# A change to a kernel

A Trainium2 kernel in raw Bass. Each change is traced through the code before it is run; then its result is given, and at the end why.

## The inputs

From the reference program:

~~~python
D_MODEL = 2048
BATCH = 1
SEQ = 512
DEPTH = 2
PLE_DIM = 256
HEAD_DIM = 128
NSA_HEADS = D_MODEL // 256
NSA_KV_GROUPS = 2
NSA_HPG = NSA_HEADS // NSA_KV_GROUPS
NSA_WIDTH = NSA_HEADS * HEAD_DIM
KV_W = NSA_KV_GROUPS * HEAD_DIM
CMP_LEN = 32
CMP_STRIDE = 16
SEL_BLOCK = 64
SEL_TOPK = 16
WINDOW = 512
Q_BLOCK = 128
HG_HEADS = D_MODEL // 256
HG_DK = 128
HG_DV = 128
HG_WIDTH = HG_HEADS * HG_DV
HG_CHUNK = 64
CONV_CH = D_MODEL
CONV_K = 31
N_EVEN = (DEPTH + 1) // 2
N_ODD = DEPTH // 2
DEEPNORM_ALPHA = (2.0 * DEPTH) ** 0.25
DEEPNORM_BETA = (8.0 * DEPTH) ** -0.25
LN_EPS = 1e-5
EVEN_SPLITS = (NSA_WIDTH, KV_W, KV_W, KV_W, KV_W, KV_W, KV_W, NSA_HEADS * 3, NSA_WIDTH,
               HG_HEADS * HG_DK, HG_HEADS * HG_DK, HG_WIDTH, HG_WIDTH)
EVEN_IN = sum(EVEN_SPLITS)
kernel_name = "hybrid_nsa_hgrn2_conformer_deepnorm"
_drawn_inputs = setup_inputs
def setup_inputs(seed: int = 0) -> dict:
    key = jax.random.key(seed)
    ks = jax.random.split(key, 24)
    def nrm(k, shape, scale):
        return jax.random.normal(k, shape, jnp.float32) * scale
    cw = CMP_LEN * HEAD_DIM
    return {
        'x': nrm(ks[0], (BATCH, SEQ, D_MODEL), 1.0),
        'p': nrm(ks[1], (DEPTH, BATCH, SEQ, PLE_DIM), 1.0),
        'ev_w_in': nrm(ks[2], (N_EVEN, D_MODEL, EVEN_IN), D_MODEL ** -0.5),
        'ev_cmp_pe_k': nrm(ks[3], (N_EVEN, CMP_LEN, HEAD_DIM), 0.1),
        'ev_cmp_w1_k': nrm(ks[4], (N_EVEN, cw, HEAD_DIM), cw ** -0.5),
        'ev_cmp_w2_k': nrm(ks[5], (N_EVEN, HEAD_DIM, HEAD_DIM), HEAD_DIM ** -0.5),
        'ev_cmp_pe_v': nrm(ks[6], (N_EVEN, CMP_LEN, HEAD_DIM), 0.1),
        'ev_cmp_w1_v': nrm(ks[7], (N_EVEN, cw, HEAD_DIM), cw ** -0.5),
        'ev_cmp_w2_v': nrm(ks[8], (N_EVEN, HEAD_DIM, HEAD_DIM), HEAD_DIM ** -0.5),
        'ev_hg_norm': 1.0 + nrm(ks[9], (N_EVEN, HG_WIDTH), 0.1),
        'hgrn_lb': nrm(ks[10], (N_EVEN, HG_HEADS * HG_DK), 1.0),
        'ev_w_out': nrm(ks[11], (N_EVEN, NSA_WIDTH + HG_WIDTH, D_MODEL),
                        (NSA_WIDTH + HG_WIDTH) ** -0.5 * DEEPNORM_BETA),
        'od_w_in': nrm(ks[12], (N_ODD, D_MODEL, 3 * CONV_CH), D_MODEL ** -0.5),
        'od_conv_w': nrm(ks[13], (N_ODD, CONV_K, CONV_CH), CONV_K ** -0.5),
        'od_conv_b': nrm(ks[14], (N_ODD, CONV_CH), 0.02),
        'od_ln_g': 1.0 + nrm(ks[15], (N_ODD, CONV_CH), 0.1),
        'od_ln_b': nrm(ks[16], (N_ODD, CONV_CH), 0.02),
        'od_w_out': nrm(ks[17], (N_ODD, CONV_CH, D_MODEL), CONV_CH ** -0.5 * DEEPNORM_BETA),
        'post_ln_g': 1.0 + nrm(ks[18], (DEPTH, D_MODEL), 0.1),
        'post_ln_b': nrm(ks[19], (DEPTH, D_MODEL), 0.02),
        'ple_w': nrm(ks[20], (DEPTH, PLE_DIM, D_MODEL), PLE_DIM ** -0.5),
        'ple_gate_w': nrm(ks[21], (DEPTH, D_MODEL, D_MODEL), D_MODEL ** -0.5),
    }
def setup_inputs(seed=0):
    import zlib
    import numpy as np
    out = dict(_drawn_inputs(seed))
    spreads = {}
    factors = {'ev_cmp_pe_k': 8.0,
     'ev_cmp_w1_k': 8.0,
     'ev_cmp_w2_k': 8.0,
     'ev_cmp_pe_v': 8.0,
     'ev_hg_norm': 4.736,
     'od_conv_b': 8.0,
     'od_ln_g': 3.973,
     'od_ln_b': 24.696}
    for name, (base, spread) in spreads.items():
        noise = np.random.default_rng([zlib.crc32(name.encode()), seed]).standard_normal(out[name].shape)
        drawn = base * np.exp(spread * noise) if base else spread * noise
        out[name] = __import__('jax').numpy.asarray(drawn.astype(out[name].dtype))
    for name, factor in factors.items():
        out[name] = (out[name] * factor).astype(out[name].dtype)
    return out
~~~

## The kernel

This version passes the check below. Parts that the changes do not touch are left out, as marked.

~~~python
import numpy as np
from contextlib import ExitStack
import concourse.bass as bass
from concourse import mybir
P = 128
T = 512
D = 2048
KC = D // P
NT = T // P
HEADS = 8
GROUPS = 2
HPG = HEADS // GROUPS
CMP_LEN, CMP_STRIDE = 32, 16
NCMP = T // CMP_STRIDE - 1
CONV_K = 31
PLE_K = 2
ALPHA = (2.0 * 2) ** 0.25
EPS = 1e-5
C_FIRST = 6
WARM_UP = 14
LAG = 6
NEG = -1e30
LN_FLOOR = 2.0 ** -63
W_KV = 0
W_HEAD = 13
W_PLE = ((61, 78), (143, 160))
W_OUT = (62, 144)
W_GATE = (79, 161)
W_CONV = 95
W_TILES = 177
G_PLE = ((61, 85), (157, 181))
G_OUT = (69, 165)
G_GATE = (93, 189)
G_CONV = 109
HALVES = (64, 32, 16, 8, 4, 2, 1)
LEVELS = 8
HALF = P // 2
MASKS = P + len(HALVES) * HALF
C_LNG = 0
C_LNB = C_LNG + 32
C_CG = C_LNB + 32
C_CB = C_CG + KC
C_CBIAS = C_CB + KC
C_CW = C_CBIAS + KC
C_NORM = C_CW + KC * CONV_K
C_LBRAW = C_NORM + HEADS
C_PE = C_LBRAW + HEADS
C_SLOPE = C_PE + 2 * CMP_LEN
C_SEEN = C_SLOPE + HEADS
C_ID = C_SEEN + 1
C_DIST = C_ID + P
C_DISTC = C_DIST + T
C_TILE = C_DISTC + NT * NCMP
NPAR = C_TILE + NT
def constants():
    t = np.arange(P)[:, None]
    slope = np.broadcast_to(2.0 ** (-8.0 * np.arange(1, HEADS + 1) / HEADS), (P, HEADS))
    seen = (t >= CMP_LEN - 1).astype(np.float32)
    x = np.arange(T)[None, :] - (T - P) - t
    dist = np.where(x <= 0, x, NEG)
    end = np.arange(NCMP) * CMP_STRIDE + CMP_LEN - 1
    tt = np.arange(NT)[None, :, None] * P + t[:, :, None]
# ... lines 63 to 67 left out
    s, u = np.arange(P)[:, None], np.arange(P)
    for e, half in enumerate(HALVES):
        second = u[u % (2 * half) >= half]
        masks[:, P + e * HALF:P + (e + 1) * HALF] = (s // (2 * half) == second // (2 * half)) & (s % (2 * half) < half)
    return cols, masks
LN_COUNTS = dict(
    half_summed=4, shift_done=1, shift_ready=1, sums_set=3, centred=16, c_summed=16, squared=16, sq_summed=16, mean_sum=1,
    var_sum=1, ln_step=6, var=1, ln_log=1, ln_guess=1, diag_d=1, diag_r=1, mean_spread=1, dev_spread=1, less_mean=16, normed=16)
class Idx:
    def __init__(self, base, mul=0, var=0):
        self.base, self.mul, self.var = base, mul, var
    def n(self, off=0):
        return self.var * self.mul + (self.base + off) if self.mul else self.base + off
    def half(self, off=0):
        return self.var * (self.mul // 2) + (self.base // 2 + off) if self.mul else self.base // 2 + off
    def plus(self, k):
        return Idx(self.base + k, self.mul, self.var)
    @property
    def slot(self):
        return self.base % 2
def wait(eng, sem, value):
    if not isinstance(value, int) or value > 0:
        eng.wait_ge(sem, value)
def build(nc, xT, wall, w1, w2, pT, par_in, masks_in, out):
    F = mybir.dt.float32
    R = mybir.dt.float32r
    U8 = mybir.dt.uint8
    ALU = mybir.AluOpType
    ACT = mybir.ActivationFunctionType
    ds = bass.ds
    x2_dram = nc.dram_tensor("x2_residual", [P, KC * T], F).ap()
    with ExitStack() as ctx:
        def sb(name, shape, dt=F):
            return ctx.enter_context(nc.sbuf_tensor(name, shape, dt))
        sems = {}
        def S(name):
            if name not in sems:
                sems[name] = ctx.enter_context(nc.semaphore(name))
            return sems[name]
# ... lines 107 to 111 left out
        Y = sb("Y", [P, KC * T])
        Z = sb("Z", [P, KC * T])
        tmp = sb("tmp", [P, 2688])
        par = sb("par", [P, NPAR])
        msk = sb("msk", [P, MASKS], U8)
        ones = sb("ones", [P, P])
# ... lines 118 to 120 left out
        kcT = sb("kcT", [P, GROUPS * NCMP])
        vc4 = sb("vc4", [P, GROUPS, P])
        gates = sb("gates", [P, 3 * HEADS, NT])
        mx = sb("mx", [P, 12])
# ... lines 125 to 129 left out
        lb = sb("lb", [P, 4, HEADS])
        ident = par[:, C_ID:C_ID + P]
        def pcol(c, j):
            return par[:, ds(j + c, 1)] if not isinstance(j, int) else par[:, c + j:c + j + 1]
        def chunk(buf, j):
            return buf[:, ds(j * T, T)] if not isinstance(j, int) else buf[:, j * T:(j + 1) * T]
        ksT, kwT, vs, vw = [[Z[:, (2 * n + g) * T:(2 * n + g + 1) * T] for g in range(GROUPS)] for n in range(4)]
        ZU = 8 * T
        prob = Z[:, ZU:ZU + 1280]
        qT = Z[:, ZU + 1280:ZU + 1792]
        ring = [Z[:, ZU + T * r:ZU + T * (r + 1)] for r in range(3)]
        pair = Z[:, ZU + 3 * T:ZU + 3 * T + T // 2]
        kp = Z[:, ZU:ZU + T]
        probT = Z[:, ZU + 1792:ZU + 3072]
        viT = Z[:, ZU + 1792:ZU + 1792 + T]
        kpT = Z[:, ZU + 1792 + T:ZU + 1792 + 2 * T]
        gg = Z[:, ZU + 3072:ZU + 3584]
        vi = gg
        kk = Z[:, ZU + 3584:ZU + 4096]
        blk = [Z[:, ZU + n * CMP_LEN * HALF:ZU + (n + 1) * CMP_LEN * HALF].rearrange("p (l n) -> p l n", l=CMP_LEN) for n in range(2)]
        sg = tmp[:, 0:T]
        osb = tmp[:, T:2 * T]
        qg = tmp[:, 2 * T:3 * T]
        sq_h = rst_h = qg
        qq = tmp[:, 3 * T:4 * T]
        state = tmp[:, 3 * T:3 * T + 3 * P]
        probcT = tmp[:, 4 * T:5 * T]
        AT = tmp[:, 4 * T:5 * T]
        probc = tmp[:, 5 * T:5 * T + P]
        probc31 = probc.rearrange("p (t n) -> p t n", t=NT)[:, :, 0:NCMP]
        nz_s = Y[:, 7 * T:8 * T]
        hz_s = Y[:, 15 * T:16 * T]
        p_raw0 = vT2 = tmp[:, 0:2 * T]
        gT = tmp[0:3 * HEADS, 2 * T:3 * T]
        gel_k = tmp[:, 3 * T:3 * T + GROUPS * NCMP]
        gel_v = tmp[:, 3 * T + 64:3 * T + 64 + GROUPS * P]
        w2_sb = tmp[:, 3 * T + 320:3 * T + 320 + 2 * P]
        hidden = [tmp[:, 4 * T + 64 + n * P:4 * T + 64 + (n + 1) * P] for n in range(2)]
        w1_sb = [Y[:, 4096 * n:4096 * (n + 1)] for n in range(2)]
        ln_sq = [tmp[:, 0:T], tmp[:, T:2 * T]]
        ln_shift = diag_d = tmp[:, 2 * T:3 * T]
        ln_sqs = tmp[:, 3 * T:4 * T]
        UW = T + CONV_K - 1
        ln_sum = diag_r = tmp[:, 2 * UW + 2 * T:2 * UW + 3 * T]
        U = [tmp[:, n * UW:(n + 1) * UW] for n in range(2)]
        conv_sg = tmp[:, 2 * UW:2 * UW + T]
        c_shift = c_diag_d = tmp[:, 2 * UW + T:2 * UW + 2 * T]
        c_sq = [Z[:, 12 * T:13 * T], Z[:, 13 * T:14 * T]]
        c_sqs = Z[:, 14 * T:15 * T]
        p_raw1 = Z[:, 14 * T:16 * T]
        POFF = (0, 128, 384, 768)
        TOFF = (0, 512, 1024, 896)
        def prob_of(ti):
            return prob[:, POFF[ti]:POFF[ti] + (ti + 1) * P]
        def pb(name):
            return ctx.enter_context(nc.psum_tensor(name, [P, T], F))
        G = [pb("G0"), pb("G1")]
        X = [pb("X0"), pb("X1"), pb("X2")]
        TB = [pb("T0"), pb("T1"), pb("T2")]
        O = X[0]
        LEVEL_AT = ((X[1], 0), (X[2], 0), (X[2], 256), (TB[2], 0), (X[0], 0), (X[0], 256), (X[1], 0), (X[1], 256))
        LEVEL_BANK_DONE = (1, 3, 3, 4, 6, 6, 8, 8)
        SCORES = ((3, X[0], 0), (2, X[1], 0), (0, X[1], 3 * P), (1, X[2], 0))
        def drained(g):
            return S(f"bank_free{g.slot}"), g.half(1)
        def frees(ins, g):
            ins.then_inc(S(f"bank_free{g.slot}"), 1)
        def landed(w):
            return S(f"w_landed{w.slot}"), w.half(1) * 16
        def after(name, n, steps):
            return S(name), steps + LN_COUNTS[name] * n
        def quarter(q):
            return slice(q * D // 4, (q + 1) * D // 4)
        def quarter_landed(n, q):
            return f"w_landed{n}" if q == 3 else f"w{n}_landed_{q}"
        def head_tile(h, k):
            return Idx(W_HEAD + 6 * h + k) if isinstance(h, int) else Idx(W_HEAD + k, 6, h)
        def before(w):
            return Idx(w.base - 6, w.mul, w.var)
# ... lines 209 to 224 left out
        def _(pool):
            pool.wait_ge(S("w_landed1"), 16)
            pool.dma_start(par[:, :], par_in).then_inc(S("par_landed"), 16)
            pool.dma_start(p_raw0, pT[0]).then_inc(S("p0_landed"), 16)
            pool.dma_start(w1_sb[0], w1[0]).then_inc(S("w1k_landed"), 16)
# ... lines 230 to 233 left out
            def residual(layer):
                for n in range(4):
                    pool.wait_ge(S(f"act_split{layer}"), 4 * (n + 1))
                    src = (xT, x2_dram)[layer][:, n * 4 * T:(n + 1) * 4 * T]
                    pool.dma_start(Y[:, n * 4 * T:(n + 1) * 4 * T], src).then_inc(S(f"res_landed{layer}_{n}"), 16)
            def x1_low(layer):
                for j in range(KC):
                    pool.wait_ge(S(f"x1_hi{layer}"), j + 1)
                    pool.tensor_tensor(a_lo[:, j, :], chunk(Y, j), a_hi[:, j, :].bitcast(F), ALU.subtract).then_inc(
                        S(f"x1_split{layer}"), 1)
            def store(layer):
                dst = (x2_dram, out)[layer]
                with pool.Fori(0, KC) as j:
                    pool.wait_ge(S(f"x_out{layer}"), j + 1)
                    pool.dma_start(chunk(dst, j), chunk(Y, j)).then_inc(S(f"stored{layer}"), 16)
# ... lines 249 to 253 left out
            def split(k, i=0):
                w = Idx(W_CONV + k, 0 if isinstance(i, int) else 10, i)
                pool.wait_ge(S("w_hi"), w.n(1))
                pool.wait_ge(S("w_split"), w.n())
                pool.tensor_tensor(w_lo[:, w.slot, :], w_raw[:, w.slot, :], w_hi[:, w.slot, :].bitcast(F),
                                   ALU.subtract).then_inc(S("w_split"), 1)
            def passed():
                pool.sem_inc(S("pool_passed"), 1)
            def sum_c(j):
                pool.wait_ge(S("conv_done"), j + 2)
                pool.wait_ge(S("first_summed"), j + 1)
                passed()
                pool.tensor_tensor(ln_sum, ln_sum, chunk(Y, j), ALU.add).then_inc(S("first_summed"), 1)
            def centre_c(c):
                pool.wait_ge(S("conv_done"), c + 2)
                passed()
                pool.tensor_tensor(chunk(Y, c), chunk(Y, c), c_shift, ALU.subtract).then_inc(S("centred"), 1)
                pool.wait_ge(*after("centred", 1, c + 1))
                pool.wait_ge(*after("c_summed", 1, c))
                passed()
                pool.tensor_tensor(ln_sum, ln_sum, chunk(Y, c), ALU.add).then_inc(S("c_summed"), 1)
                pool.wait_ge(*after("squared", 1, c + 1))
                pool.wait_ge(*after("sq_summed", 1, c))
                pool.tensor_tensor(c_sqs, c_sqs, c_sq[0], ALU.add).then_inc(S("sq_summed"), 1)
# ... lines 278 to 303 left out
        def _(pe):
            def mm(o, l, r, start=True, stop=True):
                return pe.matmul(o, l, r, start=start, stop=stop)
            def gemm(w, g):
                pe.wait_ge(S("w_split"), w.n(1))
                wait(pe, S(f"bank_free{g.slot}"), g.half())
                o = G[g.slot][:, :]
                for k in range(KC):
                    hi, lo = w_hi[:, w.slot, k * P:(k + 1) * P], w_lo[:, w.slot, k * P:(k + 1) * P]
                    mm(o, hi, a_hi[:, k, :], k == 0, False)
                    mm(o, hi, a_lo[:, k, :], False, False)
                    last = mm(o, lo, a_hi[:, k, :], False, k == KC - 1)
                last.then_inc(S("gemm_done"), 1)
            def gemm_pair(w, g, acts, between=None, quarters=False):
                for k in range(KC + LAG):
                    for n, kn in ((0, k), (1, k - LAG)):
# ... lines 320 to 324 left out
                        elif kn == 0:
                            pe.wait_ge(S("w_split"), wn.n(1))
                            pe.wait_ge(S(f"bank_free{gn.slot}"), gn.half())
                        if n == 0:
                            pe.wait_ge(S(acts), k + 1)
# ... lines 330 to 338 left out
            def gemms(w, g, n):
                with pe.Fori(0, n // 2) as i:
                    for k in range(2):
                        gemm(Idx(w + k, 2, i), Idx(g + k, 2, i))
            def ple_pack(layer, u, cs=range(8)):
                w = Idx(W_PLE[layer][u])
                for c in cs:
# ... lines 346 to 348 left out
                    g = Idx(G_PLE[layer][u] + c)
                    pe.wait_ge(S(f"bank_free{g.slot}"), g.half())
                    o = G[g.slot][:, :]
                    for k in range(PLE_K):
# ... lines 353 to 386 left out
            for n in range(4):
# ... lines 388 to 390 left out
                for m in range(NT):
                    at = slice(m * P, (m + 1) * P)
                    last = pe.transpose(TB[n % 2][:, at], vT2[:, (n % 2) * T + m * P:(n % 2) * T + (m + 1) * P], ident)
                last.then_inc(S("v_turned"), 1)
            def scores(g, keys, cmp_too, sem):
                for ti, bank, at in SCORES:
                    n = (ti + 1) * P
                    last = mm(bank[:, at:at + n], qT[:, ti * P:(ti + 1) * P], keys[g][:, 0:n])
                if cmp_too:
                    for ti in range(NT):
                        last = mm(X[2][:, 256 + 32 * ti:256 + 32 * ti + NCMP], qT[:, ti * P:(ti + 1) * P],
                                  kcT[:, g * NCMP:(g + 1) * NCMP])
                last.then_inc(S(sem), 1)
            def turn_probs(cmp_too, sem):
                if cmp_too:
                    pe.transpose(TB[2][:, 256:384], probc, ident)
                for ti in range(NT):
                    for mj in range(ti + 1):
                        at = TOFF[mj] + (ti - mj) * P
                        last = pe.transpose(TB[at // T][:, at % T:at % T + P], prob_of(ti)[:, mj * P:(mj + 1) * P], ident)
                last.then_inc(S(sem), 1)
            def values(v, g, start, stop):
                for mj in range(NT):
                    n = T - mj * P
                    last = mm(O[:, mj * P:T], v[g][:, mj * P:(mj + 1) * P], probT[:, TOFF[mj]:TOFF[mj] + n],
                              start and mj == 0, stop and mj == NT - 1)
                return last
            def level(h, l):
                bank, at = LEVEL_AT[l]
                for c in range(NT):
                    cs = slice(c * P, (c + 1) * P)
                    if l == 0:
                        last = mm(bank[:, cs], kk[:, cs], qq[:, cs])
                        continue
                    e = l - 1
                    half = HALVES[e]
                    if c == 0:
                        pe.wait_ge(S("level_ready"), h * 7 + l)
                    if half > 1:
                        keys = ring[e % 3][:, cs]
                        queries = keys.rearrange("p (b n) -> p b n", n=2 * half)[:, :, half:2 * half]
                    else:
                        keys, queries = kk[:, cs], pair[:, c * HALF:(c + 1) * HALF]
                    last = mm(bank[:, at + c * HALF:at + (c + 1) * HALF], keys, queries)
                last.then_inc(S("level_done"), 1)
            def state_sums(h):
                pe.wait_ge(S("kp_ready"), h)
                pe.wait_ge(S("vi_ready"), h)
                for c in range(NT - 1):
                    at = slice(c * P, (c + 1) * P)
                    last = mm(TB[2][:, at], kp[:, at], vi[:, at])
                last.then_inc(S("sums_done"), 1)
            def hgrn_out(h):
                pe.wait_ge(S("level_copied"), h * LEVELS)
                pe.wait_ge(S("state_ready"), h)
                for c in range(NT):
                    at = slice(c * P, (c + 1) * P)
                    last = mm(TB[0][:, at], vi[:, at], AT[:, at], True, c == 0)
                    if c:
                        last = mm(TB[0][:, at], state[:, (c - 1) * P:c * P], qg[:, at], False, True)
                last.then_inc(S("o_done"), 1)
            def head(h, g, first=False):
                w = [head_tile(h, k) for k in range(6)]
                gemm(w[0], w[0])
                if first:
                    pe.wait_ge(*drained(Idx(12)))
                    for m in range(NT):
                        last = pe.transpose(TB[2][:, 256 + 24 * m:280 + 24 * m], gT[:, m * P:(m + 1) * P],
                                            par[0:24, C_ID:C_ID + 24])
                    last.then_inc(S("gates_turned"), 1)
                else:
                    state_sums(h)
                gemm(w[1], w[1])
                if first:
                    pe.wait_ge(S("v_ready"), 4)
                    pe.wait_ge(S("cmp_ready"), 2)
                else:
                    hgrn_out(h)
                pe.wait_ge(*drained(w[0]))
                scores(g, ksT, True, "scores_s")
                gemm(w[2], w[2])
                pe.wait_ge(S("logits"), h * 12 + 8)
                scores(g, kwT, False, "scores_w")
                pe.wait_ge(S("probs"), h * 9 + 5)
                if not first:
                    pe.wait_ge(S("o_copied"), h)
                turn_probs(True, "turned_s")
                gemm(w[3], w[3])
                pe.wait_ge(S("probT_a"), h * 2 + 1)
                pe.wait_ge(S("probT_v"), h * 5 + 3)
                pe.wait_ge(S("probs"), h * 9 + 9)
                values(vs, g, True, False)
                mm(O[:, :], vc4[:, g, :], probcT, False, False)
                turn_probs(False, "turned_w")
                if not first:
                    pe.wait_ge(S("sq_ready"), h)
                    mm(X[1][:, :], ones[:, :], sq_h).then_inc(S("ms_done"), 1)
                gemm(w[4], w[4])
                pe.wait_ge(S("probT_a"), h * 2 + 2)
                pe.wait_ge(S("probT_v"), h * 5 + 5)
                values(vw, g, False, True).then_inc(S("attn_done"), 1)
                if not first:
                    pe.wait_ge(S("ms_ready"), h)
                pe.wait_ge(S("k_ready"), h + 1)
                pe.wait_ge(*drained(w[3]))
                for l in range(4):
                    level(h, l)
                gemm(w[5], w[5])
                pe.wait_ge(*drained(w[4]))
                for c in range(NT):
                    at = slice(c * P, (c + 1) * P)
                    last = pe.transpose(TB[0][:, at], viT[:, at], ident)
                last.then_inc(S("vi_turned"), 1)
                pe.wait_ge(S("kpT_ready"), h + 1)
                for c in range(NT):
                    at = slice(c * P, (c + 1) * P)
                    last = pe.transpose(TB[1][:, at], kpT[:, at], ident)
                last.then_inc(S("kp_turned"), 1)
                pe.wait_ge(S("y_attn"), h + 1)
                pe.wait_ge(S("level_copied"), h * LEVELS + 1)
                for l in range(4, LEVELS):
                    level(h, l)
# ... lines 513 to 522 left out
            def last_square():
                pe.wait_ge(S("sq_ready"), HEADS)
                mm(X[1][:, :], ones[:, :], sq_h).then_inc(S("ms_done"), 1)
            def to_tokens(bank, src):
                for m in range(NT):
                    last = mm(bank[:, m:m + 1], src[:, m * P:(m + 1) * P], ones[:, 0:1])
                return last
            def shift(sem, n):
                pe.wait_ge(sem, n)
                mm(X[0][:, :], ones[:, :], ln_sum).then_inc(S("shift_done"), 1)
            def token_mean(n):
                pe.wait_ge(*after("shift_ready", n, 1))
                pe.wait_ge(*after("c_summed", n, KC))
                to_tokens(X[0], ln_sum).then_inc(S("mean_sum"), 1)
            def token_var(n, sqs):
                pe.wait_ge(*after("sq_summed", n, KC))
                to_tokens(TB[2], sqs).then_inc(S("var_sum"), 1)
            def spread_mean(n, diag):
                pe.wait_ge(*after("diag_d", n, 1))
                mm(X[1][:, :], ones[:, :], diag).then_inc(S("mean_spread"), 1)
            def spread_dev(n):
                pe.wait_ge(*after("diag_r", n, 1))
                mm(X[2][:, :], ones[:, :], diag_r).then_inc(S("dev_spread"), 1)
# ... lines 546 to 580 left out
        def _(act):
            f = act.activation
            def split(w):
                act.wait_ge(*landed(w))
                if w.mul or w.base >= 2:
                    act.wait_ge(S("gemm_done"), w.n(-1))
                f(w_hi[:, w.slot, :], w_raw[:, w.slot, :], ACT.Copy).then_inc(S("w_hi"), 1)
            def high(j, sem):
                f(a_hi[:, j, :], chunk(Y, j), ACT.Copy).then_inc(S(sem), 1)
            def split_quarter(n, q):
                act.wait_ge(S(quarter_landed(n, q)), 16)
                f(w_hi[:, n, quarter(q)], w_raw[:, n, quarter(q)], ACT.Copy).then_inc(S("w_hi" if q == 3 else "quarter_hi"), 1)
# ... lines 593 to 598 left out
            for i in range(1, 13):
# ... lines 600 to 620 left out
                if i == 7:
# ... lines 622 to 625 left out
                    for g in range(GROUPS):
                        dst = gel_v[:, g * P:(g + 1) * P].rearrange("p (t n) -> p t n", t=NT)[:, :, 0:NCMP]
                        f(dst, src[:, g:g + 1, :].broadcast_to([P, NT, NCMP]), ACT.Gelu_apprx_tanh).then_inc(S("gelu_done"), 1)
            def prev_hz(h, hz):
                act.wait_ge(S("gemm_done"), hz.n(1))
                f(sg, G[hz.slot][:, :], ACT.Sigmoid).then_inc(S("sg_hz"), 1)
                act.wait_ge(S("vi_turned"), h)
                act.wait_ge(S("decay_q"), h)
                f(vi, TB[0][:, :], ACT.Copy).then_inc(S("vi_ready"), 1)
            def prev_square(h):
                act.wait_ge(S("o_done"), h)
                f(sq_h, TB[0][:, :], ACT.Square).then_inc(S("sq_ready"), 1)
                f(osb, TB[0][:, :], ACT.Copy).then_inc(S("o_copied"), 1)
            def prev_rms(h):
                act.wait_ge(S("ms_ready"), h)
                f(rst_h, rst_h, ACT.Ln).then_inc(S("rms_log"), 1)
                act.wait_ge(S("rms_log"), h)
                f(rst_h, rst_h, ACT.Exp, scale=-0.5).then_inc(S("rms_inv"), 1)
            def head(h, first=False):
                w = [head_tile(h, k) for k in range(7)]
                def exps(tiles, o):
                    for ti in tiles:
                        f(prob_of(ti), prob_of(ti), ACT.Exp, bias=nmx[:, o + ti:o + ti + 1],
                          accum_out=rsum[:, o + ti:o + ti + 1]).then_inc(S("exps"), 1)
                def decay(e):
                    act.wait_ge(S("gap"), h * 13 + min(2 * e + 2, 13))
                    buf = ring[e % 3] if e < 6 else pair
                    f(buf, buf, ACT.Exp).then_inc(S("decay"), 1)
# ... lines 654 to 675 left out
                for ti in range(NT):
                    f(probc31[:, ti, :], probc31[:, ti, :], ACT.Exp, bias=nmx[:, 4 + ti:5 + ti],
                      accum_out=rsum[:, 4 + ti:5 + ti]).then_inc(S("exps"), 1)
                split(w[4])
                act.wait_ge(S("gemm_done"), w[2].n(1))
# ... lines 681 to 713 left out
            def ple_out(layer, u, c):
                g = Idx(G_PLE[layer][u] + c)
                if c == 7:
                    act.wait_ge(S("gemm_done"), W_PLE[layer][u] + 1)
                else:
                    act.wait_ge(S("ple_done"), 14 * layer + 7 * u + c + 1)
                frees(f(chunk(Z, 8 * u + c), G[g.slot][:, :], ACT.Copy), g)
# ... lines 721 to 729 left out
            def square(n, c, dst, used):
                act.wait_ge(*after("centred", n, c + 1))
                if used is not None:
                    act.wait_ge(*after("sq_summed", n, used))
                f(dst, chunk(Y, c), ACT.Square).then_inc(S("squared"), 1)
            def deviation(n):
                var, dev = stat[:, 2 * NT:3 * NT], stat[:, 3 * NT:4 * NT]
                act.wait_ge(*after("var", n, 1))
                f(dev, var, ACT.Ln).then_inc(S("ln_log"), 1)
                act.wait_ge(*after("ln_log", n, 1))
                f(dev, dev, ACT.Exp, scale=-0.5).then_inc(S("ln_guess"), 1)
# ... lines 741 to 764 left out
                def x1_high(j):
                    act.wait_ge(S("x1_ready"), layer * KC + j + 1)
                    high(j, f"x1_hi{layer}")
# ... lines 768 to 781 left out
                def gate(w, g, n_out):
                    act.wait_ge(S("gemm_done"), w.n(1))
                    wait(act, S(f"x_out{layer}"), n_out)
                    frees(f(ln_sq[g.slot], G[g.slot][:, :], ACT.Sigmoid), g)
# ... lines 786 to 811 left out
            def c_tile(k, i=0):
                mul = 0 if isinstance(i, int) else 10
                return Idx(W_CONV + k, mul, i), Idx(G_CONV + k, mul, i)
            def silu_z(k, j, i=0):
                w, g = c_tile(k, i)
                act.wait_ge(S("gemm_done"), w.n(1))
                frees(f(chunk(Z, j), G[g.slot][:, :], ACT.Silu), g)
            def gate_b(k, a, i):
                w, g = c_tile(k, i)
                act.wait_ge(S("gemm_done"), w.n(1))
                act.wait_ge(*drained(c_tile(a, i)[1]))
                frees(f(conv_sg, G[g.slot][:, :], ACT.Sigmoid), g)
            def conv_slots(i, squares):
                for k in range(10):
                    split(c_tile(k + 2, i)[0])
                    if k in (0, 2, 5, 7):
                        gate_b(k, k - (2 if k in (0, 5) else 1), i)
                    if k in (4, 9):
                        silu_z(k, i * 2 + k // 5, i)
                    if squares and k >= 3:
                        square(1, i * 7 + (k - 17), c_sq[0], i * 7 + (k - 17))
# ... lines 833 to 868 left out
        def _(dve):
            tt, ts, stt = dve.tensor_tensor, dve.tensor_scalar, dve.scalar_tensor_tensor
            def split(w):
                dve.wait_ge(S("w_hi"), w.n(1))
                tt(w_lo[:, w.slot, :], w_raw[:, w.slot, :], w_hi[:, w.slot, :].bitcast(F), ALU.subtract).then_inc(S("w_split"), 1)
            def low(j, src, hi_sem, sem, n=None):
                dve.wait_ge(S(hi_sem), j + 1)
                tt(a_lo[:, j, :], src, a_hi[:, j, :].bitcast(F), ALU.subtract).then_inc(S(sem), 1)
            def p_low(raw, n):
                dve.wait_ge(S("p_hi"), n)
                tt(p_lo[:, :, :].rearrange("p k t -> p (k t)"), raw,
                   p_hi[:, :, :].rearrange("p k t -> p (k t)").bitcast(F), ALU.subtract).then_inc(S("p_split"), 1)
            def wait_alone(*waits):
                for sem, value in waits:
                    dve.wait_ge(S(sem), value)
                if not isinstance(value, int):
                    dve.sem_inc(S("passed"), 1)
            def value_tile(n):
                dve.wait_ge(S("v_turned"), n + 1)
                dve.tensor_copy((vs + vw)[n], TB[n % 2][:, :]).then_inc(S("v_ready"), 1)
# ... lines 889 to 891 left out
            def split_quarter(n, q):
                dve.wait_ge(*((S("w_hi"), n + 1) if q == 3 else (S("quarter_hi"), 2 * q + n + 1)))
                tt(w_lo[:, n, quarter(q)], w_raw[:, n, quarter(q)], w_hi[:, n, quarter(q)].bitcast(F), ALU.subtract).then_inc(
                    S("w_split" if q == 3 else "quarter_split"), 1)
# ... lines 896 to 900 left out
            for i in range(1, 13):
# ... lines 902 to 907 left out
                if t.base < 4:
# ... lines 909 to 912 left out
                    if g == 0:
                        dve.memset(blk[n][:, :, GROUPS * NCMP:HALF], 0.0).then_inc(S("cmp_pads"), 1)
                    src = G[t.slot][:, :].rearrange("p (n l) -> p l n", l=CMP_STRIDE)
                    for half in range(2):
# ... lines 917 to 932 left out
                if i == 8:
                    dve.wait_ge(S("cmp_done"), 1)
                    dve.tensor_copy(kcT[:, :], X[2][:, 0:GROUPS * NCMP]).then_inc(S("cmp_ready"), 1)
                    dve.tensor_copy(vc4[:, :, :].rearrange("p g d -> p (g d)"), TB[2][:, 0:GROUPS * P]).then_inc(S("cmp_ready"), 1)
                if 10 <= i:
                    value_tile(i - 10)
            def prev_hz(h, hz):
                dve.wait_ge(S("kp_turned"), h)
                dve.tensor_copy(kp, TB[1][:, :]).then_inc(S("kp_ready"), 1)
                dve.wait_ge(S("sg_hz"), h)
                frees(tt(hz_s, G[hz.slot][:, :], sg, ALU.mult), hz)
            def prev_state(h):
                dve.wait_ge(S("sums_done"), h)
                dve.tensor_copy(state[:, 0:P], TB[2][:, 0:P]).then_inc(S("state_step"), 1)
                dve.wait_ge(S("state_step"), h * 2 - 1)
                stt(state[:, P:2 * P], state[:, 0:P], eglast[:, 1:2], TB[2][:, P:2 * P], op0=ALU.mult, op1=ALU.add).then_inc(
                    S("state_step"), 1)
                dve.wait_ge(S("state_step"), h * 2)
                stt(state[:, 2 * P:3 * P], state[:, P:2 * P], eglast[:, 2:3], TB[2][:, 2 * P:3 * P], op0=ALU.mult,
                    op1=ALU.add).then_inc(S("state_ready"), 1)
            def prev_ms(h):
                dve.wait_ge(S("ms_done"), h)
                ts(rst_h, X[1][:, :], 1.0 / P, EPS, ALU.mult, ALU.add).then_inc(S("ms_ready"), 1)
            def prev_y(h):
                dve.wait_ge(S("rms_inv"), h)
                tt(osb, osb, rst_h, ALU.mult).then_inc(S("o_normed"), 1)
                dve.wait_ge(S("o_normed"), h)
                stt(chunk(Y, h + (HEADS - 1)), osb, pcol(C_NORM - 1, h), hz_s, op0=ALU.mult, op1=ALU.mult).then_inc(S("y_hgrn"), 1)
            def head(h, first=False):
                w = [head_tile(h, k) for k in range(7)]
                def logits(tiles, branch):
                    for ti, bank, at in SCORES:
                        n = (ti + 1) * P
                        m = 4 * branch + ti
                        dve.tensor_tensor_reduce(out=prob_of(ti), in0=bias[:, T - n:T], in1=bank[:, at:at + n], scale=1.0,
                                                 scalar=-3e38, op0=ALU.add, op1=ALU.max, accum_out=mx[:, m:m + 1]).then_inc(
                                                     S("logits"), 1)
                def normalise(branch_cols, n_exps, n_norms):
                    lo, hi = branch_cols[0][0], branch_cols[-1][0] + 4
                    dve.wait_ge(S("exps"), h * 12 + n_exps)
                    dve.reciprocal(rg[:, lo:hi], rsum[:, lo:hi]).then_inc(S("norms"), 1)
                    dve.wait_ge(S("norms"), h * 5 + n_norms)
                    for c, b in branch_cols:
                        gcol = gates[:, ds(h * 3 + b, 1), :].rearrange("p a t -> p (a t)") if not first else gates[:, b, :]
                        tt(rg[:, c:c + 4], rg[:, c:c + 4], gcol, ALU.mult).then_inc(S("norms"), 1)
                    dve.wait_ge(S("norms"), h * 5 + n_norms + len(branch_cols))
                def halves(e, buf):
                    v = buf.rearrange("p (b n) -> p b n", n=2 * HALVES[e])
                    return v[:, :, 0:HALVES[e]], v[:, :, HALVES[e]:2 * HALVES[e]]
                def gap(e):
                    if e == 6:
                        g1, g2 = halves(e, gg)
                        tt(pair.unsqueeze(2), g2, g1, ALU.subtract).then_inc(S("gap"), 1)
                        return
                    g1, g2 = halves(e, gg)
                    r1, r2 = halves(e, ring[e % 3])
                    ref = g1[:, :, HALVES[e] - 1:HALVES[e]].broadcast_to(list(g1.shape))
                    tt(r1, ref, g1, ALU.subtract).then_inc(S("gap"), 1)
                    tt(r2, g2, ref, ALU.subtract).then_inc(S("gap"), 1)
                def gate_level(e):
                    dve.wait_ge(S("decay"), h * 7 + (e + 1))
                    if e == 6:
                        tt(pair.unsqueeze(2), pair.unsqueeze(2), halves(e, qq)[1], ALU.mult).then_inc(S("level_ready"), 1)
                        return
                    r1, r2 = halves(e, ring[e % 3])
                    k1, _ = halves(e, kk)
                    _, q2 = halves(e, qq)
                    tt(r1, r1, k1, ALU.mult).then_inc(S("level_k"), 1)
                    tt(r2, r2, q2, ALU.mult).then_inc(S("level_ready"), 1)
                def take_level(l):
                    if l:
                        wait_alone(("level_copied", h * LEVELS + l), ("level_done", h * LEVELS + LEVEL_BANK_DONE[l]))
                    else:
                        dve.wait_ge(S("level_done"), h * LEVELS + 1)
                    bank, at = LEVEL_AT[l]
                    n = P if l == 0 else HALF
                    half = P if l == 0 else HALVES[l - 1]
                    src = bank[:, at:at + NT * n].rearrange("p (c b n) -> p c b n", c=NT, n=half)
                    m0 = 0 if l == 0 else P + (l - 1) * HALF
                    m = msk[:, m0:m0 + n].rearrange("p (a b n) -> p a b n", a=1, n=half).broadcast_to([P, NT, n // half, half])
                    if l == 0:
                        dst = AT.rearrange("p (c b n) -> p c b n", c=NT, n=half)
                        tt(dst, src, m, ALU.mult).then_inc(S("level_copied"), 1)
                    else:
                        dst = AT.rearrange("p (c b n) -> p c b n", c=NT, n=2 * half)[:, :, :, half:2 * half]
                        dve.copy_predicated(dst, m, src).then_inc(S("level_copied"), 1)
                split(w[1])
                if first:
                    value_tile(3)
                else:
                    prev_hz(h, before(w[5]))
                split(w[2])
                if first:
                    dve.wait_ge(S("gates_turned"), 1)
                    dve.tensor_copy(gates[:, :, :], TB[2][:, 256:256 + 24 * NT].rearrange("p (t b) -> p b t", t=NT)).then_inc(
                        S("gates_step"), 1)
                    dve.wait_ge(S("gates_step"), 1)
                    gc = gates[:, :, :].rearrange("p (h b) t -> p h b t", b=3)[:, :, 0, 0]
                    ts(gc, gc, pcol(C_SEEN, 0), None, ALU.mult).then_inc(S("gates_step"), 1)
# ... lines 1032 to 1034 left out
                slope = pcol(C_SLOPE, h)
                ts(bias[:, 0:T], par[:, C_DIST:C_DIST + T], slope, None, ALU.mult).then_inc(S("bias_ready"), 1)
                ts(bias[:, T:], par[:, C_DISTC:C_DISTC + NT * NCMP], slope, None, ALU.mult).then_inc(S("bias_ready"), 1)
                split(w[3])
                dve.wait_ge(S("sg_nz"), h + 1)
                frees(tt(nz_s, G[w[1].slot][:, :], sg, ALU.mult), w[1])
                wait_alone(("scores_s", h + 1), ("bias_ready", h * 2 + 2))
                logits(range(NT), 0)
                for ti in range(NT):
                    dve.tensor_tensor_reduce(out=probc31[:, ti, :], in0=bias[:, T + ti * NCMP:T + (ti + 1) * NCMP],
                                             in1=X[2][:, 256 + 32 * ti:256 + 32 * ti + NCMP], scale=1.0, scalar=-3e38,
                                             op0=ALU.add, op1=ALU.max, accum_out=mx[:, 4 + ti:5 + ti]).then_inc(S("logits"), 1)
                dve.wait_ge(S("logits"), h * 12 + 8)
                ts(nmx[:, 0:8], mx[:, 0:8], -1.0, None, ALU.mult).then_inc(S("neg_max"), 1)
                normalise(((0, 1), (4, 0)), 8, 1)
                for ti in range(NT):
                    ts(prob_of(ti), prob_of(ti), rg[:, ti:ti + 1], None, ALU.mult).then_inc(S("probs"), 1)
                tt(probc31, probc31, rg[:, 4:8].unsqueeze(2).broadcast_to([P, NT, NCMP]), ALU.mult).then_inc(S("probs"), 1)
                split(w[4])
                wait_alone(("scores_w", h + 1), ("turned_s", h + 1))
                logits(range(NT), 2)
                dve.wait_ge(S("logits"), h * 12 + 12)
                ts(nmx[:, 8:12], mx[:, 8:12], -1.0, None, ALU.mult).then_inc(S("neg_max"), 1)
                lbh, omlb = lb[:, 2, :], lb[:, 3, :]
                lbh, omlb = (lbh[:, 0:1], omlb[:, 0:1]) if first else (lbh[:, ds(h, 1)], omlb[:, ds(h, 1)])
                dve.wait_ge(*drained(w[2]))
                ts(sg, sg, omlb, lbh, ALU.mult, ALU.add).then_inc(S("f_step"), 1)
                dve.wait_ge(S("f_step"), h + 1)
                ts(sg, sg, LN_FLOOR, None, ALU.max).then_inc(S("f_ready"), 1)
                ts(kk, kk, omlb, None, ALU.mult).then_inc(S("k_ready"), 1)
                dve.tensor_copy(probT[:, T:2 * T], TB[1][:, :]).then_inc(S("probT_v"), 1)
                dve.tensor_copy(probT[:, 2 * T:2 * T + 256], TB[2][:, 0:256]).then_inc(S("probT_v"), 1)
                tt(probcT.rearrange("p (c t) -> p c t", c=NT), TB[2][:, 256:384].unsqueeze(1).broadcast_to([P, NT, P]),
                   par[:, C_TILE:C_TILE + NT].unsqueeze(2).broadcast_to([P, NT, P]), ALU.mult).then_inc(S("probT_v"), 1)
                normalise(((8, 2),), 12, 4)
                for ti in range(NT):
                    ts(prob_of(ti), prob_of(ti), rg[:, 8 + ti:9 + ti], None, ALU.mult).then_inc(S("probs"), 1)
                dve.wait_ge(S("logf"), h + 1)
                for c in range(NT):
                    at = gg[:, c * P:(c + 1) * P]
                    dve.tensor_tensor_scan(at, ones[:, :], at, 0.0, ALU.mult, ALU.add).then_inc(S("scan"), 1)
                split(w[5])
                dve.wait_ge(S("turned_w"), h + 1)
                dve.tensor_copy(probT[:, T:2 * T], TB[1][:, :]).then_inc(S("probT_v"), 1)
                dve.tensor_copy(probT[:, 2 * T:2 * T + 256], TB[2][:, 0:256]).then_inc(S("probT_v"), 1)
                if not first:
                    prev_ms(h)
                dve.wait_ge(S("scan"), h * 4 + 4)
                for e in range(3):
                    gap(e)
                dve.wait_ge(S("sg_hq"), h + 1)
                frees(tt(qq, G[w[3].slot][:, :], sg, ALU.mult), w[3])
                dve.wait_ge(S("k_ready"), h + 1)
                dve.wait_ge(*drained(w[3]))
                for e in range(3):
# ... lines 1090 to 1095 left out
                g4 = gg.rearrange("p (c t) -> p c t", c=NT)
                tt(kpT.rearrange("p (c t) -> p c t", c=NT), g4[:, :, P - 1:P].broadcast_to([P, NT, P]), g4,
                   ALU.subtract).then_inc(S("gap_k"), 1)
                dve.wait_ge(S("level_done"), h * LEVELS + 4)
# ... lines 1100 to 1126 left out
            def centre(n, c):
                tt(chunk(Y, c), chunk(Y, c), c_shift if n == 1 else ln_shift, ALU.subtract).then_inc(S("centred"), 1)
            def add_last(n, c, sqs, sq):
                dve.wait_ge(*after("centred", n, c + 1))
                dve.wait_ge(*after("c_summed", n, c))
                tt(ln_sum, ln_sum, chunk(Y, c), ALU.add).then_inc(S("c_summed"), 1)
                dve.wait_ge(*after("squared", n, c + 1))
                dve.wait_ge(*after("sq_summed", n, c))
                tt(sqs, sqs, sq, ALU.add).then_inc(S("sq_summed"), 1)
            def statistics(n, diag_of_mean, between=None):
                mean, off, var, dev, rr = [stat[:, k * NT:(k + 1) * NT] for k in range(5)]
                def spread(dst, src):
                    return tt(dst.rearrange("p (c t) -> p c t", c=NT), ident.unsqueeze(1).broadcast_to([P, NT, P]),
                              src.unsqueeze(2).broadcast_to([P, NT, P]), ALU.mult)
# ... lines 1141 to 1163 left out
            def minus_mean(j):
                tt(chunk(Y, j), chunk(Y, j), X[1][:, :], ALU.subtract).then_inc(S("less_mean"), 1)
            def over_deviation(n, j):
                dve.wait_ge(*after("less_mean", n, j + 1))
                tt(chunk(Y, j), chunk(Y, j), X[2][:, :], ALU.mult).then_inc(S("normed"), 1)
# ... lines 1169 to 1171 left out
                def out_chunk(w, g, j):
                    dve.wait_ge(S("gemm_done"), w.n(1))
                    frees(stt(chunk(Y, j), chunk(Y, j), ALPHA, G[g.slot][:, :], op0=ALU.mult, op1=ALU.add), g)
# ... lines 1175 to 1233 left out
                def gate(g, j, n_gate):
                    dve.wait_ge(*drained(g))
                    tt(ln_sq[g.slot], ln_sq[g.slot], chunk(Z, j), ALU.mult).then_inc(S("ple_gated"), 1)
                    dve.wait_ge(S("ple_gated"), n_gate)
                    tt(chunk(Y, j), chunk(Y, j), ln_sq[g.slot], ALU.add).then_inc(S(f"x_out{layer}"), 1)
# ... lines 1239 to 1263 left out
            EVEN, ODD = TB[0][:, :], TB[1][:, :]
            def conv(j, k, i, u):
# ... lines 1266 to 1270 left out
                for n in range(CONV_K):
                    src, acc = U[u][:, n:n + T], (EVEN, ODD)[n % 2]
                    cw = par[:, ds(j * CONV_K + (C_CW + n), 1)]
                    if n == 0:
                        dve.wait_ge(S("conv_done"), j + 1)
                        ts(acc, src, cw, pcol(C_CBIAS, j), ALU.mult, ALU.add).then_inc(S("tap"), 1)
                    elif n == 1:
                        ts(acc, src, cw, None, ALU.mult).then_inc(S("tap"), 1)
                    else:
                        dve.wait_ge(S("tap"), j * CONV_K + (n - 1))
                        stt(acc, src, cw, acc, op0=ALU.mult, op1=ALU.add).then_inc(S("tap"), 1)
                dve.wait_ge(S("tap"), j * CONV_K + CONV_K)
                dve.tensor_copy(chunk(Y, j), ODD).then_inc(S("odd_copied"), 1)
# ... lines 1284 to 1297 left out
            def gate_c(j):
                dve.wait_ge(S("silu_c"), j + 1)
                if j >= 12:
                    dve.wait_ge(*drained(Idx(G_CONV + 32 + j)))
                tt(chunk(Y, j), chunk(Y, j), chunk(Z, j), ALU.mult).then_inc(S("gated"), 1)
# ... lines 1303 to 1322 left out
def chunks(a):
    return np.ascontiguousarray(a.reshape(-1, P, a.shape[-1]).transpose(1, 0, 2)).reshape(P, -1)
def tiles(w):
    n = w.shape[1] // P
    return w.reshape(KC, P, n, P).transpose(2, 1, 0, 3).reshape(n, P, D)
def kernel(x, p, ev_w_in, ev_cmp_pe_k, ev_cmp_w1_k, ev_cmp_w2_k, ev_cmp_pe_v, ev_cmp_w1_v, ev_cmp_w2_v, ev_hg_norm,
# ... lines 1329 to 1333 left out
    at, parts = 0, {}
# ... lines 1335 to 1341 left out
    def ple(layer):
        w = np.asarray(ple_w)[layer].reshape(PLE_K, P, 2, 8, P)
        return w.transpose(2, 1, 3, 0, 4).reshape(2, P, D)
# ... lines 1345 to 1352 left out
    def vec(v):
        return np.asarray(v).reshape(-1, P).T
    cols, masks = constants()
    taps = np.asarray(od_conv_w)[0].reshape(CONV_K, KC, P).transpose(2, 1, 0).reshape(P, -1)
    par = np.concatenate([vec(post_ln_g), vec(post_ln_b), vec(od_ln_g), vec(od_ln_b), vec(od_conv_b), taps,
                          vec(ev_hg_norm), vec(hgrn_lb), np.asarray(ev_cmp_pe_k)[0].T, np.asarray(ev_cmp_pe_v)[0].T, cols], axis=1)
    def w1(w):
        return np.asarray(w)[0].reshape(CMP_LEN, P, P).transpose(1, 0, 2).reshape(P, -1)
# ... lines 1361 to 1371 left out
    args = [nc.dram_tensor(n, v.shape, mybir.dt.from_np(v.dtype), kind="ExternalInput").ap() for n, v in arrays.items()]
    out = nc.dram_tensor("out", (P, KC * T), mybir.dt.float32, kind="ExternalOutput").ap()
# ... lines 1374 to 1378 left out
~~~

## The check

Each version is built for the chip and then run in the instruction-level simulator with its race detector on. The run must end, and the outputs must be finite and agree with the reference within bounds. A version can fail by a data race, a semaphore race, a deadlock, NaN or inf, wrong values, a read of memory that it has not written, or a refusal by the build. The simulator fills memory that was never written with NaN and refuses most reads of bytes that still belong to an earlier tile. The race detector takes semaphore waits and drains, with what follows from them, as order. Queue order serves between TensorE's matmuls and transposes, except in the row-tile case below; on another engine it does not order a compute instruction's write after an earlier compute instruction's read, whatever the distance. It also counts as data races, when nothing orders them, two engines on one PSUM bank and 32-partition quadrant, reads included; two matmuls from different row tiles of one tiling mode into one bank and quadrant; and two Pool instructions in which different Q7 cores both read or both write the same 16 partitions, the cores being counted from each operand's start partition. A wait on an engine's compute instruction covers its earlier compute instructions. Most reads of SBUF or PSUM bytes last written under another tensor's name are refused, padding included.

## Change 1, to the kernel above

~~~diff
--- before.py
+++ after.py
@@ -153,7 +153,7 @@
         sq_h = rst_h = qg
         qq = tmp[:, 3 * T:4 * T]
         state = tmp[:, 3 * T:3 * T + 3 * P]
-        probcT = tmp[:, 4 * T:5 * T]
+        probcT = tmp[:, 4 * T:4 * T + P]
         AT = tmp[:, 4 * T:5 * T]
         probc = tmp[:, 5 * T:5 * T + P]
         probc31 = probc.rearrange("p (t n) -> p t n", t=NT)[:, :, 0:NCMP]
@@ -480,7 +480,9 @@
                 pe.wait_ge(S("probT_v"), h * 5 + 3)
                 pe.wait_ge(S("probs"), h * 9 + 9)
                 values(vs, g, True, False)
-                mm(O[:, :], vc4[:, g, :], probcT, False, False)
+                for ti in range(NT):
+                    rows = slice(32 * ti, 32 * ti + 32)
+                    mm(O[:, ti * P:(ti + 1) * P], vc4[rows, g, :], probcT[rows, :], False, False)
                 turn_probs(False, "turned_w")
                 if not first:
                     pe.wait_ge(S("sq_ready"), h)
@@ -1064,8 +1066,7 @@
                 ts(kk, kk, omlb, None, ALU.mult).then_inc(S("k_ready"), 1)
                 dve.tensor_copy(probT[:, T:2 * T], TB[1][:, :]).then_inc(S("probT_v"), 1)
                 dve.tensor_copy(probT[:, 2 * T:2 * T + 256], TB[2][:, 0:256]).then_inc(S("probT_v"), 1)
-                tt(probcT.rearrange("p (c t) -> p c t", c=NT), TB[2][:, 256:384].unsqueeze(1).broadcast_to([P, NT, P]),
-                   par[:, C_TILE:C_TILE + NT].unsqueeze(2).broadcast_to([P, NT, P]), ALU.mult).then_inc(S("probT_v"), 1)
+                dve.tensor_copy(probcT, TB[2][:, 256:384]).then_inc(S("probT_v"), 1)
                 normalise(((8, 2),), 12, 4)
                 for ti in range(NT):
                     ts(prob_of(ti), prob_of(ti), rg[:, 8 + ti:9 + ti], None, ALU.mult).then_inc(S("probs"), 1)
~~~

### Trace

1. Hunks in order.
   - Hunk 1: `probcT` becomes `tmp[:, 4 * T:4 * T + P]`, that is 128 columns instead of 512. It still lies on the start of `AT`.
   - Hunk 2: in `head` on the PE, one matmul `mm(O[:, :], vc4[:, g, :], probcT, ...)` becomes four. For ti = 0..3 the operands are rows 32·ti to 32·ti+31 of `vc4` and `probcT`, and the output is `O[:, ti*128:(ti+1)*128]`. `O` is `X[0]`, one PSUM bank.
   - Hunk 3: in `head` on the DVE, the masked broadcast multiply into `probcT` becomes `dve.tensor_copy(probcT, TB[2][:, 256:384])`, still incrementing `probT_v` once.

2. Hunk 1, bytes. `probcT` now covers tmp columns 2048..2175, and `AT` covers 2048..2559. Does anything rely on columns 2176..2559 having been filled by the old `probcT`? `take_level(0)` writes with n = P and `dst = AT.rearrange("p (c b n) -> p c b n", c=NT, n=half)`, which is 4 × 128 = 512 columns. The later levels use `copy_predicated` onto that. `AT` is therefore fully written under the name `tmp` before `hgrn_out` reads it.

3. Hunk 3, producer and legality. `turn_probs(True, "turned_s")` issues `pe.transpose(TB[2][:, 256:384], probc, ident)`, 128 × 128 fp32. The DVE copy reads one PSUM input and writes SBUF, which is a legal placement, and the shapes are both [128, 128]. The DVE waited earlier with `wait_alone(("scores_w", h + 1), ("turned_s", h + 1))`, so the transpose has completed. The increments of `probT_v` in this stretch remain three (two copies of `probT`, one of `probcT`), and two more follow after `turned_w`: 5 per head. The PE wait `h * 5 + 3` still covers the copy.

4. Hunks 2 and 3, values. Does the row slice pick the same terms? `probc31` is `(t n)` with t = 4 and 31 of 32 columns, so row 32t+n of the transposed block is tile t's compressed probability n. `gel_v` is filled by the same `(p (t n))` broadcast over t, which gives `vc4` four row copies of the compressed values. Previously `C_TILE` selected the row block by tile; now rows 32·ti..32·ti+31 do it directly. The constant's exact definition and the pad clearing are in omitted lines of `constants` and elsewhere. The visible layout agrees with the new sum.

5. Hunk 2, accumulation. `values(vs, g, True, False)` starts with `start and mj == 0`, whose output is `O[:, 0:512]`, so every column's bit is set on all four quadrants. The four new matmuls have start False, and they add. Each output has 128 columns, starting at 0, 128, 256 and 384: inside the bank. Operand start partitions are 0, 32, 64 and 96 on both sides and equal for each pair. The Trainium skill's TensorE page names those as the row tile positions. No refusal follows.

6. Hunk 2, order among the four. The stationary operand for ti = 0 is `vc4[0:32, g, :]`, K = 32 and M = 128: row tile 0. For ti = 1 it is `vc4[32:64, g, :]`, row tile 32; then 64 and 96. All four have the same tiling mode, 32 rows by 128 columns. Each output spans 128 partitions, so it touches all four quadrants of `X[0]`. Do the disjoint columns keep them apart? The bank and quadrants are identical, and the Trainium skill's PSUM page says that two TensorE writes from different row tiles of one tiling mode into one bank and quadrant raise the collision, at four or more fp32 columns per matmul. Here there are 128 columns.

7. Does any wait stand between them? The loop body is `rows = slice(32 * ti, 32 * ti + 32)` followed by `mm(O[:, ti * P:(ti + 1) * P], ...)`. There is no `wait_ge` and no `then_inc`. Queue order does not serve across row tiles under the check, and `mm` with stop False adds no synchronisation. So ti = 0 against ti = 1 is already unordered, in the first head, on every schedule. The same holds for 1 against 2 and 2 against 3.

8. Neighbours. `values(vs, ...)` before and the later `values(vw, ...)` use full 128-row operands, a different tiling mode. The following `turn_probs(False, "turned_w")` writes `TB` banks, not `X[0]`. `X[1]` is taken by the sum-of-squares matmul. Nothing there changes the finding, and no wait cycle is added or removed.

9. Weighing: layout, counts, initialisation and accumulation bits close. The certain fault is the four row-tile matmuls into `X[0]` with nothing between them, met in head 0. The expected outcome is a reported data race on that PSUM bank.

Verdict before the run: it fails with a data race (chance of passing: 5 in 100).

### Result

The version failed with a data race.

~~~text
PsumBankConflict: PSUM bank conflict (core 0): PE WRITE(X0) and the earlier PE WRITE(X0) both use PSUM bank 2, partitions 0-31, and nothing orders them: the earlier instruction is PE instruction #949 and engine PE is only synchronized with PE instructions through #896. PSUM collision: two Tensor Engine matmuls from different row tiles (stationary operands at SBUF partitions 0 and 32, tiling mode 32x128) write the same PSUM bank quadrant (partitions 0-127 and 0-127) without ordering. The PE array runs different row tiles of one tiling mode concurrently; on trn2 this is NRT error 1004 (PSUM_COLLISION) at 4 or more fp32 columns per matmul and silently wrong sums at 1-2 columns.
Prior Instruction I-1501 :  PE Matmult out=[dt.float32@X0_set:[[512, 128], [1, 128]]] in=[dt.float32@tmp_set+2048:[[2688, 32], [1, 128]], dt.float32@vc4_set:[[256, 32], [1, 128]]] start_tensor_calc=False stop_tensor_calc=False tile_size=(32, 128) tile_position=(0, 0) 
Current Instruction I-1502 :  PE Matmult out=[dt.float32@X0_set+128:[[512, 128], [1, 128]]] in=[dt.float32@tmp_set+88064:[[2688, 32], [1, 128]], dt.float32@vc4_set+8192:[[256, 32], [1, 128]]] start_tensor_calc=False stop_tensor_calc=False tile_size=(32, 128) tile_position=(32, 0) 
~~~

## Trying a fix

Steps 6 and 7 found it: I-1501 and I-1502 are the ti = 0 and ti = 1 matmuls, tile positions (0, 0) and (32, 0), both writing X0. Each must complete before the next starts; a semaphore wait supplies that and keeps the row slices.

~~~diff
--- before.py
+++ after.py
@@ -483,5 +483,9 @@
                 for ti in range(NT):
                     rows = slice(32 * ti, 32 * ti + 32)
-                    mm(O[:, ti * P:(ti + 1) * P], vc4[rows, g, :], probcT[rows, :], False, False)
+                    if ti:
+                        pe.wait_ge(S("row_tile_done"), h * 3 + ti)
+                    last = mm(O[:, ti * P:(ti + 1) * P], vc4[rows, g, :], probcT[rows, :], False, False)
+                    if ti < NT - 1:
+                        last.then_inc(S("row_tile_done"), 1)
                 turn_probs(False, "turned_w")
                 if not first:
~~~

Matmuls 0 to 2 each increment on completion, and the next one waits for h * 3 + ti, so all three pairs are ordered and three counts per head match. Between heads, attn_done and the wait on y_attn should order tile 96 before the next tile 0, though some of those lines are left out. The new semaphore needs one free slot, and the loop needs registers for its counts. The values rest on the left-out mask and pads. These risks look small. Chance of passing: 88 in 100.

The patched version passed the check.

The run confirms that the three waits order the four row tiles, and that the sums, the counts and the new semaphore hold; the patched version was not run on a chip. The patch cures the fault and keeps the sliced product, the narrow `probcT` and its plain copy. It gives up the overlap of the four matmuls. No other printed place needs mending.

## Why change 1 failed

The check, the message and the Trainium skill's PSUM page give the rule: matmuls from different row tiles of one tiling mode need ordering when they write one bank and quadrant, whatever their columns. The page reports error 1004 at four or more fp32 columns; each matmul here has 128, so a chip would be harmed as well. Before the change a single 128-row matmul did this product, so it had no row tiles to order.

The trace in hindsight. Steps 6 and 7 decided it: four row tiles, one bank, all quadrants, and no wait inside the loop.

Step 4 rests partly on left-out lines: `constants`, which defines the `C_TILE` columns, and whatever clears the pad columns of `gel_v` and `probc`. The failing run stopped before its output was compared. The patched version keeps the four-slice sum and its outputs passed, so the row selection of step 4 and the accumulation of step 5 hold within the check's bounds.

To carry over. When one full-height matmul is split by contraction rows into different row tiles of one tiling mode (slices of 32 rows here), check whether any two of them write one PSUM bank and quadrant with nothing that orders them; disjoint columns do not separate different row tiles.
